# A change to a kernel

A Trainium2 kernel in Tile. Each change is traced through the code before it is run; then its result is given, and at the end why.

## The inputs

From the reference program:

~~~python
D_MODEL = 1024
BATCH = 1
SEQ = 512
DEPTH = 2
GRID_W = 64
CTX_LEN = 256
HEAD_DIM = 128
A_HEADS = 4
A_KV_HEADS = 2
B_HEADS = 4
B_KV_HEADS = 2
Q_WIDTH = (A_HEADS + B_HEADS) * HEAD_DIM
KV_WIDTH = 2 * (A_KV_HEADS + B_KV_HEADS) * HEAD_DIM
BLOCK = 128
WINDOW = 128
ROPE_THETA = 10000.0
FNET_GROUPS = 4
D_FF = 2816
CONV_W = 3
N_MOD = 6
N_ATTN_LAYERS = (DEPTH + 1) // 2
N_FOURIER_LAYERS = DEPTH // 2
EPS = 1e-6
kernel_name = "hybrid_dit_attn_fnet_convffn"
F32 = jnp.float32
_drawn_inputs = setup_inputs
def setup_inputs(seed: int = 0) -> dict:
    key = jax.random.key(seed)
    ks = jax.random.split(key, 17)
    def nrm(k, shape, scale):
        return jax.random.normal(k, shape, F32) * scale
    return {
        "x": nrm(ks[0], (BATCH, SEQ, D_MODEL), 1.0),
        "c": nrm(ks[1], (BATCH, D_MODEL), 1.0),
        "ctx": nrm(ks[2], (BATCH, CTX_LEN, D_MODEL), 1.0),
        "c_ctx": nrm(ks[3], (D_MODEL,), 1.0),
        "mod_w": nrm(ks[4], (DEPTH, D_MODEL, N_MOD * D_MODEL), 0.5 * D_MODEL ** -0.5),
        "mod_b": nrm(ks[5], (DEPTH, N_MOD * D_MODEL), 0.02),
        "norm_g": 1.0 + nrm(ks[6], (DEPTH, 4, D_MODEL), 0.02),
        "attn_w_in": nrm(ks[7], (N_ATTN_LAYERS, D_MODEL, Q_WIDTH + KV_WIDTH), D_MODEL ** -0.5),
        "attn_w_out": nrm(ks[8], (N_ATTN_LAYERS, Q_WIDTH, D_MODEL), Q_WIDTH ** -0.5),
        "q_norm_g": 1.0 + nrm(ks[9], (N_ATTN_LAYERS, HEAD_DIM), 0.02),
        "k_norm_g": 1.0 + nrm(ks[10], (N_ATTN_LAYERS, HEAD_DIM), 0.02),
        "sink": nrm(ks[11], (N_ATTN_LAYERS, B_HEADS), 0.5),
        "fourier_w_out": nrm(ks[12], (N_FOURIER_LAYERS, D_MODEL, D_MODEL), D_MODEL ** -0.5),
        "ffn_w_up": nrm(ks[13], (DEPTH, D_MODEL, 2 * D_FF), D_MODEL ** -0.5),
        "ffn_conv_w": nrm(ks[14], (DEPTH, CONV_W, 2 * D_FF), CONV_W ** -0.5),
        "ffn_conv_b": nrm(ks[15], (DEPTH, 2 * D_FF), 0.02),
        "ffn_w_down": nrm(ks[16], (DEPTH, D_FF, D_MODEL), D_FF ** -0.5),
    }
def setup_inputs(seed=0):
    import zlib
    import numpy as np
    out = dict(_drawn_inputs(seed))
    spreads = {}
    factors = {'norm_g': 3.229, 'q_norm_g': 8.0, 'k_norm_g': 8.0, 'sink': 64.0, 'ffn_conv_b': 5.395}
    for name, (base, spread) in spreads.items():
        noise = np.random.default_rng([zlib.crc32(name.encode()), seed]).standard_normal(out[name].shape)
        drawn = base * np.exp(spread * noise) if base else spread * noise
        out[name] = __import__('jax').numpy.asarray(drawn.astype(out[name].dtype))
    for name, factor in factors.items():
        out[name] = (out[name] * factor).astype(out[name].dtype)
    return out
~~~

## The kernel

This version passes the check below. Parts that the changes do not touch are left out, as marked.

~~~python
import math
from contextlib import ExitStack, contextmanager
import numpy as np
import concourse.bass as bass
import concourse.tile as tile
from concourse import mybir
from concourse._compat import with_exitstack
F32 = mybir.dt.float32
F32R = mybir.dt.float32r
BF16 = mybir.dt.bfloat16
I32 = mybir.dt.int32
AF = mybir.ActivationFunctionType
ALU = mybir.AluOpType
AX = mybir.AxisListType
PSUM = bass.MemoryType.PSUM
P = 128
D = 1024
KC = D // P
T = 512
TT = T // P
HT = T // 2
TC = 256
NK = TC + T
DFF = 2816
NF = DFF // P
HALVES = [(0, 14), (14, 8)]
NSKEW = 5
EPS = 1e-6
SCALE = P ** -0.5
NEG = -1e30
C_C, C_CC, C_MB, C_NG, C_CW, C_CB = 0, 8, 16, 112, 176, 440
C_SINK, C_QG, C_KG, C_ALL = 528, 532, 660, 788
K_ID, K_SEL, K_ALL = 0, 128, 640
@with_exitstack
def kernel_body(ctx: ExitStack, tc: tile.TileContext, a):
    nc = tc.nc
    V, S, G, PE, SY = nc.vector, nc.scalar, nc.gpsimd, nc.tensor, nc.sync
    cnt = [0]
    nbufs = {}
    def mk(pool, shape, dt=F32, tag=None, bufs=1):
        cnt[0] += 1
        n = nbufs.setdefault((id(pool), tag), (pool, bufs))[1]
        return pool.tile(shape, dt, tag=tag, name=f"{tag}_{cnt[0]}", bufs=n)
    @contextmanager
    def later(n):
        p = tc.cur_priority
        tc.cur_priority = p + n
        yield
        tc.cur_priority = p
    def f(ap):
        return ap.bitcast(F32)
    def mm3(out, ah, al, bh, bl, start, stop):
        PE.matmul(out, lhsT=ah, rhs=bh, start=start, stop=False)
        PE.matmul(out, lhsT=ah, rhs=bl, start=False, stop=False)
        PE.matmul(out, lhsT=al, rhs=bh, start=False, stop=stop)
    def split(h, l, src):
        S.copy(out=h, in_=src)
        V.tensor_tensor(out=l, in0=src, in1=f(h), op=ALU.subtract)
    cp = ctx.enter_context(tc.tile_pool(name="cp", bufs=1))
    wp = ctx.enter_context(tc.tile_pool(name="wp", bufs=1))
    def raw(shape, src):
        t = mk(wp, shape, F32, "raw", 3)
        SY.dma_start(out=t, in_=src)
        return t
    def wpair(shape):
        return mk(wp, shape, F32R, "wh", 4), mk(wp, shape, F32R, "wl", 4)
    cols = mk(cp, [P, C_ALL], F32, "cols")
    SY.dma_start(out=cols, in_=a["cols"])
    con = mk(cp, [P, K_ALL], F32, "con")
    xT = mk(cp, [P, KC, T], F32, "xT")
    yT = mk(cp, [P, KC, T], F32, "yT")
    hh = mk(cp, [P, KC, T], F32R, "hh")
    hl = mk(cp, [P, KC, T], F32R, "hl")
    ident = con[:, K_ID:K_ID + P]
    ones32 = mk(cp, [P, 32], F32, "ones32")
    V.memset(ones32, 1.0)
    mods = mk(cp, [P, 2, 6, KC], F32, "mods")
    der = mk(cp, [P, 2, 4, KC], F32, "der")
    scol = mk(cp, [P, 2, KC], F32, "scol")
    def ng(l, i):
        return cols[:, C_NG + (l * 4 + i) * KC:C_NG + (l * 4 + i + 1) * KC]
    def rsqrt(y, v, t):
        V.tensor_scalar(out=t.bitcast(I32), in0=v.bitcast(I32), scalar1=1, scalar2=None, op0=ALU.logical_shift_right)
        V.tensor_scalar(out=y.bitcast(I32), in0=t.bitcast(I32), scalar1=-1.0, scalar2=float(0x5F3759DF),
                        op0=ALU.mult, op1=ALU.add)
        for _ in range(3):
            V.tensor_tensor(out=t, in0=y, in1=y, op=ALU.mult)
            V.scalar_tensor_tensor(out=t, in0=t, scalar=-0.5, in1=v, op0=ALU.mult, op1=ALU.mult)
            V.scalar_tensor_tensor(out=y, in0=t, scalar=1.5, in1=y, op0=ALU.add, op1=ALU.mult)
    def stat_add(ps, sq, n, first, last):
        w = n // 4
        for j in range(4):
            PE.matmul(ps[32 * j:32 * j + 32, :w], lhsT=ones32, rhs=sq[:, j * w:(j + 1) * w], start=first, stop=last)
    def stat_bcast(ps, pps, n):
        w = n // 4
        v = mk(cp, [P, HT // 4], F32, "st_v", 2)[:, :w]
        t = mk(cp, [P, HT // 4], F32, "st_t", 2)[:, :w]
        r = mk(cp, [P, HT // 4], F32, "st_r", 2)[:, :w]
        V.tensor_scalar(out=v, in0=ps[:, :w], scalar1=1.0 / D, scalar2=EPS, op0=ALU.mult, op1=ALU.add)
        rsqrt(r, v, t)
        R = mk(pps, [P, T], F32, "misc", 2)
        for j in range(4):
            PE.matmul(R[:, j * w:(j + 1) * w], lhsT=con[:, K_SEL + j * P:K_SEL + (j + 1) * P], rhs=r,
                      start=True, stop=True)
        Rs = mk(cp, [P, HT], F32, "Rs", 3)
        S.copy(out=Rs[:, :n], in_=R[:, :n])
        return Rs[:, :n]
    def mod_one(h, l, src, am, bm, R):
        n = src.shape[-1]
        t = mk(cp, [P, HT], F32, "md_t", 2)[:, :n]
        V.scalar_tensor_tensor(out=t, in0=src, scalar=am, in1=R, op0=ALU.mult, op1=ALU.mult)
        S.activation(out=h, in_=t, func=AF.Identity, bias=bm, scale=1.0)
        V.scalar_tensor_tensor(out=l, in0=t, scalar=bm, in1=f(h), op0=ALU.add, op1=ALU.subtract)
    halves = [slice(0, HT), slice(HT, T)]
    class YStat:
        def __init__(self):
            self.acc = mk(cp, [P, T], F32, "acc", 1)
            self.n = [0, 0]
        def add(self, pps, src, hs):
            sl = slice(hs[0] * HT, (hs[-1] + 1) * HT)
            n = self.n[hs[0]]
# ... lines 122 to 135 left out
                stat_add(self.ps[h], sq[:, halves[h]], HT, False, True)
    def boundary(ys, h, l, gi, pps, nxt=None, out=None):
        hs = halves[h]
        R = stat_bcast(ys.ps[h], pps, HT)
        ps = mk(pps, [P, T], F32, "misc", 2) if nxt else None
        for k in range(KC):
            t = mk(cp, [P, HT], F32, "md_t", 2)
            V.scalar_tensor_tensor(out=t, in0=yT[:, k, hs], scalar=der[:, l, gi, k:k + 1], in1=R, op0=ALU.mult,
                                   op1=ALU.mult)
            (G if k % 2 else V).tensor_tensor(out=xT[:, k, hs], in0=xT[:, k, hs], in1=t, op=ALU.add)
            if nxt:
                sq = mk(cp, [P, T], F32, "sq", 2)
                S.activation(out=sq[:, :HT], in_=xT[:, k, hs], func=AF.Square)
                stat_add(ps, sq, HT, k == 0, k == KC - 1)
            elif k % 2:
                SY.dma_start(out=out[:, k - 1:k + 1, hs], in_=xT[:, k - 1:k + 1, hs])
        if nxt:
            R = stat_bcast(ps, pps, HT)
            am, bm = nxt
            for k in range(KC):
                mod_one(hh[:, k, hs], hl[:, k, hs], xT[:, k, hs], am[:, k:k + 1], bm[:, k:k + 1], R)
    def gemv_jobs(jobs, pps):
        for l, v in jobs:
            acc = mk(cp, [P, D], F32, "gacc", 1)
            for kk in range(4):
                w = raw([P, 2, D], a["mod_r"][l * 6 + v - 2, kk])
                for i in range(2):
                    k = 2 * kk + i
                    if k == 0:
                        V.tensor_scalar(out=acc, in0=w[:, i, :], scalar1=scol[:, 0, k:k + 1], scalar2=None,
                                        op0=ALU.mult)
                    else:
                        V.scalar_tensor_tensor(out=acc, in0=w[:, i, :], scalar=scol[:, 0, k:k + 1], in1=acc,
                                               op0=ALU.mult, op1=ALU.add)
                yield
            ps = mk(pps, [P, T], F32, "misc", 2)
            for j in range(4):
                PE.matmul(ps[32 * j:32 * j + 32, :256], lhsT=ones32, rhs=acc[:, j * 256:(j + 1) * 256], start=True,
                          stop=True)
            rs = mk(cp, [P, T], F32, "sq", 2)
            S.copy(out=rs[:, :256], in_=ps[:, :256])
            tp = mk(pps, [P, T], F32, "misc", 2)
            for b in range(2):
                PE.transpose(out=tp[:, b * P:(b + 1) * P], in_=rs[:, b * P:(b + 1) * P], identity=ident)
            mo = C_MB + l * 48 + v * KC
            V.tensor_tensor(out=mods[:, l, v, :].rearrange("p (j b) -> p j b", b=2),
                            in0=tp[:, :256].rearrange("p (b j r) -> p j b r", b=2, r=32)[:, :, :, 0],
                            in1=cols[:, mo:mo + KC].rearrange("p (j b) -> p j b", b=2), op=ALU.add)
            if v in (1, 4):
                V.scalar_tensor_tensor(out=der[:, l, v // 2, :], in0=mods[:, l, v, :], scalar=1.0, in1=ng(l, v // 2),
                                       op0=ALU.add, op1=ALU.mult)
            elif v in (2, 5):
                V.tensor_tensor(out=der[:, l, v // 2 + (v == 5), :], in0=mods[:, l, v, :],
                                in1=ng(l, v // 2 + (v == 5)), op=ALU.mult)
            yield
    def pump(it, n=1):
        with later(400):
            for _ in range(n):
                next(it, None)
    gem0 = None
    with ExitStack() as es:
        ap = es.enter_context(tc.tile_pool(name="ap", bufs=1, reuse_waits="tile"))
        Q = yT.rearrange("p a b -> p (a b)").rearrange("p (t d) -> p t d", d=D)
        K = mk(ap, [P, 6, T], F32, "K")
        Vv = mk(ap, [P, 6, T], F32, "V")
        qsc = mk(ap, [P, 4, TT], F32, "qsc")
        maskb = mk(ap, [P, 2, P], BF16, "maskb")
        identb = mk(ap, [P, P], BF16, "identb")
        with ExitStack() as e1:
            pj = e1.enter_context(tc.tile_pool(name="pj", bufs=1, reuse_waits="tile"))
            pps = e1.enter_context(tc.tile_pool(name="pps", bufs=1, space=PSUM, reuse_waits="tile"))
            rope = mk(pj, [P, 2, TT, P], F32, "rope")
            cT = mk(pj, [P, KC, TC], F32, "cT")
            for k in range(0, KC, 2):
                SY.dma_start(out=xT[:, k:k + 2, :], in_=a["xT"][:, k:k + 2, :])
            SY.dma_start(out=con, in_=a["con"])
            S.activation(out=scol, in_=cols[:, C_C:C_C + 16].rearrange("p (a b) -> p a b", a=2), func=AF.Silu)
            spad = mk(pj, [P, KC, 32], F32, "spad")
            V.memset(spad, 0.0)
            V.tensor_copy(out=spad[:, :, 0:2], in_=scol.rearrange("p a b -> p b a"))
            modc = mk(pj, [P, KC, 2, 2], F32, "modc")
            derc = mk(pj, [P, KC, 2], F32, "derc")
            def mod_tile(c):
                w = raw([P, KC, 256], a["mod_s"][c])
                ps = mk(pps, [P, T], F32, "misc", 2)
                for k in range(KC):
                    j = k % 4
                    PE.matmul(ps[32 * j:32 * j + 32, :256], lhsT=spad[:, k, :], rhs=w[:, k, :], start=k < 4,
                              stop=k >= 4)
                rs = mk(cp, [P, T], F32, "sq", 2)[:, :256]
                S.copy(out=rs, in_=ps[:, :256])
                tp = mk(pps, [P, T], F32, "misc", 2)
                for b in range(2):
                    PE.transpose(out=tp[:, b * P:(b + 1) * P], in_=rs[:, b * P:(b + 1) * P], identity=ident)
                md = modc[:, c, :, :]
                V.reduce_sum(out=md, in_=tp[:, :256].rearrange("p (b j r) -> p b r j", b=2, r=32)[:, :, 0:2, :],
                             axis=AX.X)
                V.tensor_tensor(out=md, in0=md, in1=cols[:, C_MB:C_MB + 16].rearrange("p (v k) -> p k v", v=2)[
                    :, c, :].unsqueeze(2).to_broadcast([P, 2, 2]), op=ALU.add)
                V.tensor_scalar(out=derc[:, c, :], in0=md[:, 1, :], scalar1=1.0, scalar2=ng(0, 0)[:, c:c + 1],
                                op0=ALU.add, op1=ALU.mult)
            def x_stats(src, n):
                ps = mk(pps, [P, T], F32, "misc", 2)
                for k in range(KC):
                    sq = mk(cp, [P, T], F32, "sq", 2)
                    S.activation(out=sq[:, :n], in_=src[:, k, :], func=AF.Square)
                    stat_add(ps, sq, n, k == 0, k == KC - 1)
                return stat_bcast(ps, pps, n)
            ch = mk(pj, [P, KC, TC], F32R, "ch")
            cl = mk(pj, [P, KC, TC], F32R, "cl")
            tiles = [(hh, hl, t, 2 + t) for t in range(TT)] + [(ch, cl, t, t) for t in range(2)]
            acc = [mk(pps, [P, T], F32, "mm", 6) for _ in tiles]
            Rx = [x_stats(xT[:, :, s], HT) for s in halves]
            rw = None
            wk_ = []
            for c in range(KC):
                mod_tile(c)
                if c == 0:
                    SY.dma_start(out=cT, in_=a["cT"])
                    Rc = x_stats(cT, TC)
                if c % 2 == 0:
                    rw = raw([P, 2, T], a["w_kva"][c // 2])
                    wh, wl = wpair([P, 2, T])
                    split(wh, wl, rw)
                for s, R in zip(halves, Rx):
                    mod_one(hh[:, c, s], hl[:, c, s], xT[:, c, s], derc[:, c, 0:1], modc[:, c, 0, 0:1], R)
                mod_one(ch[:, c, :], cl[:, c, :], cT[:, c, :], derc[:, c, 1:2], modc[:, c, 0, 1:2], Rc)
                for ps, (sh, sl, t, b) in zip(acc, tiles):
                    tk = slice(t * P, (t + 1) * P)
                    mm3(ps, sh[:, c, tk], sl[:, c, tk], wh[:, c % 2, :], wl[:, c % 2, :], c == 0, c == KC - 1)
            SY.dma_start(out=rope, in_=a["rope"])
            mask = mk(cp, [P, HT], F32, "md_t", 2).rearrange("p (a b) -> p a b", a=2)
            SY.dma_start(out=mask, in_=a["mask"])
            V.tensor_copy(out=maskb, in_=mask)
            V.tensor_copy(out=identb, in_=ident)
            def roped(dst, src, t0, gcol):
                n = src.shape[1]
                if gcol is not None:
                    g = mk(pj, [P, 2, 256], F32, "rp_g", 1)[:, :n, :]
                    V.tensor_tensor(out=g.rearrange("p t (h d) -> p (t h) d", d=P),
                                    in0=src.rearrange("p t (h d) -> p (t h) d", d=P),
                                    in1=cols[:, gcol:gcol + P].unsqueeze(1).to_broadcast([P, 2 * n, P]), op=ALU.mult)
                    src = g
                t2 = mk(pj, [P, 2, 256], F32, "rp_t", 1)[:, :n, :]
                sv = src.rearrange("p t (h s d) -> p t h s d", s=2, d=64)
                tv = t2.rearrange("p t (h s d) -> p t h s d", s=2, d=64)
                for s in range(2):
                    V.tensor_tensor(out=tv[:, :, :, s, :], in0=sv[:, :, :, 1 - s, :],
                                    in1=rope[:, 1, t0:t0 + n, s * 64:(s + 1) * 64].unsqueeze(2).to_broadcast(
                                        [P, n, 2, 64]), op=ALU.mult)
                d4 = dst.rearrange("p t (h d) -> p t h d", d=P)
                V.tensor_tensor(out=d4, in0=src.rearrange("p t (h d) -> p t h d", d=P),
                                in1=rope[:, 0, t0:t0 + n, :].unsqueeze(2).to_broadcast([P, n, 2, P]), op=ALU.mult)
                V.tensor_tensor(out=dst, in0=dst, in1=t2, op=ALU.add)
            def head_stats(ps, out):
                n = ps.shape[1] * 256
                sq = mk(cp, [P, T], F32, "sq", 2)
                S.activation(out=sq[:, :n].rearrange("p (t c) -> p t c", c=256), in_=ps, func=AF.Square)
                V.reduce_sum(out=out, in_=sq[:, :n].rearrange("p (a d) -> p a d", d=P), axis=AX.X)
# ... lines 295 to 300 left out
            def k_out(dst, src, t0, is_ctx, gcol):
                if not is_ctx:
                    roped(dst, src, t0, gcol)
                elif gcol is None:
                    S.copy(out=dst, in_=src)
                else:
                    V.tensor_tensor(out=dst.rearrange("p t (h d) -> p t h d", d=P),
                                    in0=src.rearrange("p t (h d) -> p t h d", d=P),
                                    in1=cols[:, gcol:gcol + P].unsqueeze(1).unsqueeze(1).to_broadcast(
                                        [P, src.shape[1], 2, P]), op=ALU.mult)
            for ps, (sh, sl, t, b) in zip(acc, tiles):
                S.copy(out=Vv[:, b, 0:256], in_=ps[:, 256:512])
                src = ps[:, 0:256].unsqueeze(1)
                head_stats(src, kst[:, b, :])
                k_out(K[:, b:b + 1, 0:256], src, t, sh is ch, C_KG)
            kv = kst.rearrange("p a b -> p (a b)")
            V.tensor_scalar(out=kv, in0=kv, scalar1=1.0 / P, scalar2=EPS, op0=ALU.mult, op1=ALU.add)
            rsqrt(krs, kv, ktm)
# ... lines 319 to 323 left out
            def group_weights(g):
# ... lines 325 to 330 left out
                return out
            def project(ws, sh, sl, t0):
                ps = mk(pps, [P, 2, 256], F32, "mm", 6)
                for i in range(2):
# ... lines 335 to 341 left out
            for g, kind in enumerate(["kb", "vb", "qa", "qa", "qb", "qb"]):
                ws = group_weights(g)
                for sh, sl, t0, kb in (blocks if kind[0] != "q" else blocks[:2]):
# ... lines 345 to 349 left out
                    else:
                        qi = g - 2
                        dst = Q[:, t0:t0 + 2, qi * 256:(qi + 1) * 256]
                        if kind == "qa":
                            head_stats(ps, qst[:, qi, t0:t0 + 2, :].rearrange("p a b -> p (a b)"))
                            roped(dst, ps, t0, C_QG)
                        else:
                            roped(dst, ps, t0, None)
                if g == 3:
# ... lines 359 to 364 left out
        with ExitStack() as e2:
            at = e2.enter_context(tc.tile_pool(name="at", bufs=1, reuse_waits="tile"))
            aps = e2.enter_context(tc.tile_pool(name="aps", bufs=1, space=PSUM, reuse_waits="tile"))
            class OnePs:
                def tile(self, shape, dt, tag, name, bufs):
                    return aps.tile(shape, dt, tag="tr", name=name, bufs=1)
            gem0 = gemv_jobs([(0, v) for v in (2, 3, 4, 5)], OnePs())
            def pv(head, Ps, vh, vl):
                is_a = head < 4
                po = mk(aps, [P, T], F32, "O", 1)
                for kt in range(6):
                    t = kt - 2
                    lo, hi = (0, 4) if is_a or kt < 2 else (max(0, t - 1), min(4, t + 2))
                    c0, c1 = lo * P, hi * P
                    pt = mk(aps, [P, T], F32, "PT", 2)
                    for j in range(lo, hi):
                        off = kt * P if is_a or kt < 2 else TC + (t - max(0, j - 1)) * P
                        PE.transpose(out=pt[:, j * P:(j + 1) * P], in_=Ps[j][:, off:off + P], identity=ident)
                    th = mk(at, [P, T], F32R, "th", 2)
                    tl = mk(at, [P, T], F32R, "tl", 2)
                    split(th[:, c0:c1], tl[:, c0:c1], pt[:, c0:c1])
                    mm3(po[:, c0:c1], vh[:, kt, :], vl[:, kt, :], th[:, c0:c1], tl[:, c0:c1], kt == 0, kt == 5)
                split(hh[:, head, :], hl[:, head, :], po)
            pend = None
            for kv in range(4):
                is_a = kv < 2
                c0 = kv * P
                kh, kl = wpair([P, NK])
                for b0, nb in ((0, 2), (2, 4)):
                    pt = mk(aps, [P, T], F32, "tr", 1)
                    for b in range(nb):
                        PE.transpose(out=pt[:, b * P:(b + 1) * P], in_=K[:, b0 + b, c0:c0 + P], identity=ident)
                    split(kh[:, b0 * P:(b0 + nb) * P], kl[:, b0 * P:(b0 + nb) * P], pt[:, :nb * P])
                vh, vl = wpair([P, 6, P])
                split(vh, vl, Vv[:, :, c0:c0 + P])
                for hq in range(2):
                    head = 2 * kv + hq
                    qh = mk(at, [P, T], F32R, "qh", 2)
                    ql = mk(at, [P, T], F32R, "ql", 2)
                    pt = mk(aps, [P, T], F32, "tr", 1)
                    for j in range(TT):
                        PE.transpose(out=pt[:, j * P:(j + 1) * P], in_=Q[:, j, head * P:(head + 1) * P],
                                     identity=ident)
                    split(qh, ql, pt)
                    Ps = []
                    for j in range(TT):
                        qs = slice(j * P, (j + 1) * P)
                        ps = mk(aps, [P, 1024], F32, "S", 2)
                        pr = mk(at, [P, NK], F32, "P", 6)
                        mx = mk(at, [P, 6], F32, "mx", 6)
                        if is_a:
                            for i in range(2):
# ... lines 417 to 439 left out
                        else:
                            sc = SCALE
                            sk = cols[:, C_SINK + head - 4:C_SINK + head - 3]
                            V.tensor_scalar(out=mx[:, 0:1], in0=mx[:, 0:1], scalar1=SCALE, scalar2=sk,
                                            op0=ALU.mult, op1=ALU.max)
                            V.tensor_scalar(out=mx[:, 1:2], in0=mx[:, 0:1], scalar1=-1.0, scalar2=None,
                                            op0=ALU.mult)
                        S.activation(out=pr[:, :n], in_=reg, func=AF.Exp, bias=mx[:, 1:2], scale=sc,
                                     accum_out=mx[:, 2:3])
                        if not is_a:
# ... lines 450 to 452 left out
                        G.tensor_scalar(out=pr[:, :n], in0=pr[:, :n], scalar1=mx[:, 4:5], scalar2=0.0,
                                        op0=ALU.mult, op1=ALU.add)
                        Ps.append(pr)
                    if pend is not None:
                        pv(*pend)
                    pump(gem0, 3)
                    pend = (head, Ps, vh, vl)
            pv(*pend)
            pump(gem0, 1000)
    pps = ctx.enter_context(tc.tile_pool(name="fps", bufs=1, space=PSUM, reuse_waits="tile"))
    n0 = (der[:, 0, 2, :], mods[:, 0, 3, :])
    n1 = (der[:, 1, 0, :], mods[:, 1, 0, :])
    n2 = (der[:, 1, 2, :], mods[:, 1, 3, :])
    def y_mm(pps, wts, movs, hs, start=True):
        ps = mk(pps, [P, T], F32, "mm", 6)
        sl = slice(hs[0] * HT, (hs[-1] + 1) * HT)
        n = len(wts)
        for i, ((wh, wl), (bh, bl)) in enumerate(zip(wts, movs)):
            mm3(ps[:, sl], wh, wl, bh[:, sl], bl[:, sl], i == 0, i == n - 1)
        return ps[:, sl], sl
    def out_proj(xp):
        ys = YStat()
        ws = {}
        O = [(hh[:, k, :], hl[:, k, :]) for k in range(KC)]
# ... lines 477 to 496 left out
    def ffn(l, xp, pre, mid, gem):
        ys = YStat()
        H = [(hh[:, k, :], hl[:, k, :]) for k in range(KC)]
        def up_weights(fi, i, r, extra):
# ... lines 501 to 505 left out
            return [(wh[:, k, :], wl[:, k, :]) for k in range(KC)]
        def up_mm(ps, w, sl):
            for k, ((wh, wl), (bh, bl)) in enumerate(zip(w, H)):
                mm3(ps[:, sl], wh, wl, bh[:, sl], bl[:, sl], k == 0, k == KC - 1)
# ... lines 510 to 541 left out
        for u, (fi, i, w, ps) in enumerate(first):
# ... lines 543 to 590 left out
    with ExitStack() as es:
        xp = es.enter_context(tc.tile_pool(name="xp", bufs=1, reuse_waits="tile"))
        ys = out_proj(xp)
        ys = ffn(0, xp, lambda: boundary(ys, 1, 0, 1, pps, n0), lambda y: boundary(y, 0, 0, 3, pps, n1),
                 gemv_jobs([(1, v) for v in range(6)], pps))
    with ExitStack() as es:
        up = es.enter_context(tc.tile_pool(name="up", bufs=1, reuse_waits="tile"))
        M1 = 258
        A = [mk(up, [P, 4, M1], F32R, "A%d" % i) for i in range(2)]
        B = [mk(up, [P, 4, 256], F32R, "B%d" % i) for i in range(2)]
        N = [mk(up, [4, M1], F32R, "N%d" % i) for i in range(2)]
        zs = ExitStack()
        zp = zs.enter_context(tc.tile_pool(name="zp", bufs=1, reuse_waits="tile"))
# ... lines 604 to 606 left out
        for dst, name in ((ft, "dft_c"), (ct, "dft_lc"), (st, "dft_ls")):
            r = raw(list(dst[0].shape), a[name])
            split(dst[0], dst[1], r)
        Z = [mk(zp, [P, TT, 4, M1], F32R, "Z%d" % i) for i in range(2)]
        boundary(ys, 1, 0, 3, pps, n1)
        for t in range(TT):
            ts_ = slice(t * P, (t + 1) * P)
            for g in range(4):
# ... lines 615 to 618 left out
                split(Z[0][:, t, g, :], Z[1][:, t, g, :], ps[:, :M1])
        def over_tokens(dst, sl, tab, n):
            ps = mk(pps, [P, T], F32, "mm", 6)
            m = dst[0].shape[0]
# ... lines 623 to 631 left out
        wk = es.enter_context(tc.tile_pool(name="wk", bufs=1, reuse_waits="tile"))
        ys = YStat()
# ... lines 634 to 658 left out
    with ExitStack() as es:
        xp = es.enter_context(tc.tile_pool(name="xp", bufs=1, reuse_waits="tile"))
        y1 = ys
        boundary(y1, 0, 1, 1, pps, n2)
        ys = ffn(1, xp, lambda: boundary(y1, 1, 1, 1, pps, n2),
                 lambda y: boundary(y, 0, 1, 3, pps, None, a["out"]), None)
        boundary(ys, 1, 1, 3, pps, None, a["out"])
def _constants():
    con = np.zeros((P, K_ALL), np.float32)
    con[:, K_ID:K_ID + P] = np.eye(P)
    for j in range(4):
        con[32 * j, K_SEL + j * P:K_SEL + (j + 1) * P] = 1.0
    q = np.arange(P)[:, None]
    s = np.arange(P)[None, :]
    mask = np.stack([np.where(s >= q, 0.0, NEG), np.where(s <= q, 0.0, NEG)], 1).astype(np.float32)
# ... lines 674 to 692 left out
def _layout(i):
    def colv(v):
        return np.asarray(v).reshape(-1, P).T
    perm = np.arange(P).reshape(2, 2, 32).transpose(1, 0, 2).reshape(P)
    rep = [np.broadcast_to(np.asarray(i[n]).reshape(1, -1)[:, p], (P, len(p)))
           for n, p in (("sink", np.arange(4)), ("q_norm_g", perm), ("k_norm_g", perm))]
    cols = np.concatenate([colv(i["c"]), colv(i["c_ctx"]), colv(i["mod_b"]), colv(i["norm_g"]),
                           colv(i["ffn_conv_w"]), colv(i["ffn_conv_b"])] + rep, 1)
    def chan(v):
        return v.T.reshape(KC, P, -1).transpose(1, 0, 2)
    w_in = i["attn_w_in"][0]
    hp = np.concatenate([perm, P + perm])
    def rows(cidx):
        return w_in[:, cidx].reshape(KC, P, -1)
    kva = rows(np.concatenate([1024 + hp, 1280 + np.arange(256)])).reshape(4, 2, P, T).transpose(0, 2, 1, 3)
    wi = [rows(c).transpose(1, 0, 2) for c in
          [1536 + hp, 1792 + np.arange(256), hp, 256 + hp, 512 + hp, 768 + hp]]
    mw = i["mod_w"].reshape(2, KC, P, 6, KC, P)
    mod_s = mw[0, :, :, 0:2].transpose(3, 1, 0, 2, 4).reshape(KC, P, KC, 256)
    mr = i["mod_w"].reshape(2, 4, 2, P, 6, D).transpose(0, 4, 1, 3, 2, 5).reshape(12, 4, P, 2, D)
    w_out = i["attn_w_out"][0].reshape(KC, P, 4, 256).transpose(2, 1, 0, 3)
    w_up = i["ffn_w_up"].reshape(2, KC, P, 2, NF, P).transpose(0, 4, 2, 3, 1, 5)
    wd = i["ffn_w_down"].reshape(2, NF, P, KC, P)
    out = {}
# ... lines 717 to 719 left out
    lo = wf[:, :P]
    hi = np.concatenate([np.zeros((4, 1, D), np.float32), wf[:, :P:-1]], 1)
    w_f = np.stack([lo, hi], 1).reshape(4, 2, P, KC, P).transpose(3, 2, 0, 1, 4)
    out.update(cols=cols, xT=chan(i["x"][0]), cT=chan(i["ctx"][0]), mod_s=mod_s, mod_r=mr[2:], w_kva=kva, w_in=np.stack(wi),
               w_out=w_out, w_up=w_up, w_f=w_f, w_ny=wf[:, P])
    return out
def kernel(**inputs):
    import concourse.bacc as bacc
    from concourse.bass_utils import run_bass_kernel_spmd
    nc = bacc.Bacc("TRN2", target_bir_lowering=False, num_devices=1)
    arrays = {**_layout({k: np.asarray(v) for k, v in inputs.items()}), **_constants()}
    arrays = {"in_" + k: np.ascontiguousarray(v) for k, v in arrays.items()}
    a = {}
    for n, v in arrays.items():
        a[n[3:]] = nc.dram_tensor(n, v.shape, mybir.dt.from_np(v.dtype), kind="ExternalInput").ap()
    a["out"] = nc.dram_tensor("out_xT", (P, KC, T), F32, kind="ExternalOutput").ap()
    with tile.TileContext(nc) as tc:
        kernel_body(tc, a)
    r = run_bass_kernel_spmd(nc, [arrays], core_ids=[0])
    o = r.results[0]["out_xT"]
    return np.ascontiguousarray(o.transpose(1, 0, 2).reshape(D, T).T).reshape(1, T, D)
~~~

## The check

Each version is built for the chip and then run in the instruction-level simulator with its race detector on. The run must end, and the outputs must be finite and agree with the reference within bounds. A version can fail by a data race, a semaphore race, a deadlock, NaN or inf, wrong values, a read of memory that it has not written, or a refusal by the build. The simulator fills memory that was never written with NaN and refuses most reads of bytes that still belong to an earlier tile. Tile gives a tile its slot at its first write; tiles of one tag take their slots in the order in which the code first writes them, while other ready work may be reordered; a deadlock over slots is found when the kernel is built. The race detector takes semaphore waits and drains, with what follows from them, as order. Queue order serves between TensorE's matmuls and transposes, except in the row-tile case below; on another engine it does not order a compute instruction's write after an earlier compute instruction's read, whatever the distance. It also counts as data races, when nothing orders them, two engines on one PSUM bank and 32-partition quadrant, reads included; two matmuls from different row tiles of one tiling mode into one bank and quadrant; and two Pool instructions in which different Q7 cores both read or both write the same 16 partitions, the cores being counted from each operand's start partition. A wait on an engine's compute instruction covers its earlier compute instructions. Most reads of SBUF or PSUM bytes last written under another tensor's name are refused, padding included.

## Change 1, to the kernel above

~~~diff
--- before.py
+++ after.py
@@ -29,7 +29,7 @@
 SCALE = P ** -0.5
 NEG = -1e30
 C_C, C_CC, C_MB, C_NG, C_CW, C_CB = 0, 8, 16, 112, 176, 440
-C_SINK, C_QG, C_KG, C_ALL = 528, 532, 660, 788
+C_SINK, C_ALL = 528, 532
 K_ID, K_SEL, K_ALL = 0, 128, 640
 @with_exitstack
 def kernel_body(ctx: ExitStack, tc: tile.TileContext, a):
@@ -91,20 +91,20 @@
         w = n // 4
         for j in range(4):
             PE.matmul(ps[32 * j:32 * j + 32, :w], lhsT=ones32, rhs=sq[:, j * w:(j + 1) * w], start=first, stop=last)
-    def stat_bcast(ps, pps, n):
+    def stat_bcast(ps, pps, n, pool=None, tag="misc"):
         w = n // 4
-        v = mk(cp, [P, HT // 4], F32, "st_v", 2)[:, :w]
-        t = mk(cp, [P, HT // 4], F32, "st_t", 2)[:, :w]
-        r = mk(cp, [P, HT // 4], F32, "st_r", 2)[:, :w]
+        v, t, r = (mk(pool if w > HT // 4 else cp, [P, w], F32, "st_%s%d" % (c, w), 2 - (w > HT // 4)) for c in "vtr")
         V.tensor_scalar(out=v, in0=ps[:, :w], scalar1=1.0 / D, scalar2=EPS, op0=ALU.mult, op1=ALU.add)
         rsqrt(r, v, t)
-        R = mk(pps, [P, T], F32, "misc", 2)
+        R = mk(pps, [P, T], F32, tag, 2)
         for j in range(4):
-            PE.matmul(R[:, j * w:(j + 1) * w], lhsT=con[:, K_SEL + j * P:K_SEL + (j + 1) * P], rhs=r,
-                      start=True, stop=True)
-        Rs = mk(cp, [P, HT], F32, "Rs", 3)
-        S.copy(out=Rs[:, :n], in_=R[:, :n])
-        return Rs[:, :n]
+            PE.matmul(R[:, j * w:(j + 1) * w], lhsT=con[:, K_SEL + j * P:K_SEL + (j + 1) * P], rhs=r, start=True,
+                      stop=True)
+        out = []
+        for o in range(0, n, HT):
+            out.append(mk(cp, [P, HT], F32, "Rs", 3))
+            S.copy(out=out[-1], in_=R[:, o:o + HT])
+        return out
     def mod_one(h, l, src, am, bm, R):
         n = src.shape[-1]
         t = mk(cp, [P, HT], F32, "md_t", 2)[:, :n]
@@ -136,7 +136,7 @@
                 stat_add(self.ps[h], sq[:, halves[h]], HT, False, True)
     def boundary(ys, h, l, gi, pps, nxt=None, out=None):
         hs = halves[h]
-        R = stat_bcast(ys.ps[h], pps, HT)
+        R, = stat_bcast(ys.ps[h], pps, HT)
         ps = mk(pps, [P, T], F32, "misc", 2) if nxt else None
         for k in range(KC):
             t = mk(cp, [P, HT], F32, "md_t", 2)
@@ -150,15 +150,22 @@
             elif k % 2:
                 SY.dma_start(out=out[:, k - 1:k + 1, hs], in_=xT[:, k - 1:k + 1, hs])
         if nxt:
-            R = stat_bcast(ps, pps, HT)
+            R, = stat_bcast(ps, pps, HT)
             am, bm = nxt
             for k in range(KC):
                 mod_one(hh[:, k, hs], hl[:, k, hs], xT[:, k, hs], am[:, k:k + 1], bm[:, k:k + 1], R)
+    def derive(l, v):
+        if v in (1, 4):
+            V.scalar_tensor_tensor(out=der[:, l, v // 2, :], in0=mods[:, l, v, :], scalar=1.0, in1=ng(l, v // 2),
+                                   op0=ALU.add, op1=ALU.mult)
+        elif v in (2, 5):
+            n = v // 2 + (v == 5)
+            V.tensor_tensor(out=der[:, l, n, :], in0=mods[:, l, v, :], in1=ng(l, n), op=ALU.mult)
     def gemv_jobs(jobs, pps):
         for l, v in jobs:
             acc = mk(cp, [P, D], F32, "gacc", 1)
             for kk in range(4):
-                w = raw([P, 2, D], a["mod_r"][l * 6 + v - 2, kk])
+                w = raw([P, 2, D], a["mod_r"][v, kk])
                 for i in range(2):
                     k = 2 * kk + i
                     if k == 0:
@@ -181,18 +188,33 @@
             V.tensor_tensor(out=mods[:, l, v, :].rearrange("p (j b) -> p j b", b=2),
                             in0=tp[:, :256].rearrange("p (b j r) -> p j b r", b=2, r=32)[:, :, :, 0],
                             in1=cols[:, mo:mo + KC].rearrange("p (j b) -> p j b", b=2), op=ALU.add)
-            if v in (1, 4):
-                V.scalar_tensor_tensor(out=der[:, l, v // 2, :], in0=mods[:, l, v, :], scalar=1.0, in1=ng(l, v // 2),
-                                       op0=ALU.add, op1=ALU.mult)
-            elif v in (2, 5):
-                V.tensor_tensor(out=der[:, l, v // 2 + (v == 5), :], in0=mods[:, l, v, :],
-                                in1=ng(l, v // 2 + (v == 5)), op=ALU.mult)
+            derive(l, v)
+            yield
+    def gemv_pe(pps):
+        for j in range(2):
+            ps = mk(pps, [P, T], F32, "gm", 1)
+            for k in range(KC):
+                w = raw([P, 2048], a["mod_p"][j, k])
+                for q in range(4):
+                    PE.matmul(ps[32 * q:32 * q + 32, :], lhsT=spad[:, k, :], rhs=w[:, q * T:(q + 1) * T],
+                              start=k == 0, stop=k == KC - 1)
+                yield
+            rs = mk(cp, [P, T], F32, "sq", 2)
+            S.copy(out=rs, in_=ps)
+            tp = mk(pps, [P, T], F32, "gm", 1)
+            for b in range(4):
+                PE.transpose(out=tp[:, b * P:(b + 1) * P], in_=rs[:, b * P:(b + 1) * P], identity=ident)
+            V.tensor_tensor(out=mods[:, 0, 2 * j + 2:2 * j + 4, :].rearrange("p v k -> p (v k)").rearrange(
+                                "p (j b) -> p j b", b=4),
+                            in0=tp.rearrange("p (b j r) -> p j b r", b=4, r=32)[:, :, :, 0],
+                            in1=cols[:, C_MB + 16 * j + 16:C_MB + 16 * j + 32].rearrange("p (j b) -> p j b", b=4),
+                            op=ALU.add)
+            for v in (2 * j + 2, 2 * j + 3):
+                derive(0, v)
             yield
     def pump(it, n=1):
-        with later(400):
-            for _ in range(n):
-                next(it, None)
-    gem0 = None
+        for _ in range(n):
+            next(it, None)
     with ExitStack() as es:
         ap = es.enter_context(tc.tile_pool(name="ap", bufs=1, reuse_waits="tile"))
         Q = yT.rearrange("p a b -> p (a b)").rearrange("p (t d) -> p t d", d=D)
@@ -201,69 +223,119 @@
         qsc = mk(ap, [P, 4, TT], F32, "qsc")
         maskb = mk(ap, [P, 2, P], BF16, "maskb")
         identb = mk(ap, [P, P], BF16, "identb")
+        nsink = mk(ap, [P, 4], F32, "nsink")
         with ExitStack() as e1:
             pj = e1.enter_context(tc.tile_pool(name="pj", bufs=1, reuse_waits="tile"))
             pps = e1.enter_context(tc.tile_pool(name="pps", bufs=1, space=PSUM, reuse_waits="tile"))
             rope = mk(pj, [P, 2, TT, P], F32, "rope")
+            gqk = mk(pj, [P, 2 * P], F32, "gqk")
             cT = mk(pj, [P, KC, TC], F32, "cT")
-            for k in range(0, KC, 2):
-                SY.dma_start(out=xT[:, k:k + 2, :], in_=a["xT"][:, k:k + 2, :])
-            SY.dma_start(out=con, in_=a["con"])
+            hold = [None, None] + [v.rearrange("p a b -> p (a b)")[:, :2048].rearrange("p (k n) -> p k n", n=256)
+                                   for v in (yT[:, 0:4, :], yT[:, 4:8, :], K, Vv)] + [None, None]
+            tails = [v.rearrange("p a b -> p (a b)")[:, 2048:].rearrange("p (k n) -> p k n", n=256) for v in (K, Vv)]
+            def load_mod(c):
+                if c == KC - 1:
+                    for i in range(2):
+                        SY.dma_start(out=tails[i], in_=a["mod_s"][c, :, 4 * i:4 * i + 4, :])
+                    return
+                if hold[c] is None:
+                    hold[c] = raw([P, KC, 256], a["mod_s"][c])
+                else:
+                    SY.dma_start(out=hold[c], in_=a["mod_s"][c])
+            kva = {}
+            def load_kva(c):
+                kva[c] = raw([P, 2, T], a["w_kva"][c])
+            for o, s in enumerate(halves):
+                for k in range(0, KC, 4):
+                    SY.dma_start(out=xT[:, k:k + 4, s], in_=a["xT"][:, o, k:k + 4, :])
+                if o == 0:
+                    SY.dma_start(out=con, in_=a["con"])
+                    load_mod(0)
+            load_kva(0)
+            load_mod(1)
+            for k in range(0, KC, 4):
+                SY.dma_start(out=cT[:, k:k + 4, :], in_=a["cT"][:, k:k + 4, :])
+            for c in range(2, KC):
+                load_mod(c)
+                if c % 2 == 0:
+                    load_kva(c // 2)
             S.activation(out=scol, in_=cols[:, C_C:C_C + 16].rearrange("p (a b) -> p a b", a=2), func=AF.Silu)
-            spad = mk(pj, [P, KC, 32], F32, "spad")
+            spad = mk(ap, [P, KC, 32], F32, "spad")
             V.memset(spad, 0.0)
             V.tensor_copy(out=spad[:, :, 0:2], in_=scol.rearrange("p a b -> p b a"))
             modc = mk(pj, [P, KC, 2, 2], F32, "modc")
             derc = mk(pj, [P, KC, 2], F32, "derc")
             def mod_tile(c):
-                w = raw([P, KC, 256], a["mod_s"][c])
+                w = [tails[k // 4][:, k % 4, :] if c == KC - 1 else hold[c][:, k, :] for k in range(KC)]
                 ps = mk(pps, [P, T], F32, "misc", 2)
                 for k in range(KC):
                     j = k % 4
-                    PE.matmul(ps[32 * j:32 * j + 32, :256], lhsT=spad[:, k, :], rhs=w[:, k, :], start=k < 4,
+                    PE.matmul(ps[32 * j:32 * j + 32, :256], lhsT=spad[:, k, :], rhs=w[k], start=k < 4,
                               stop=k >= 4)
                 rs = mk(cp, [P, T], F32, "sq", 2)[:, :256]
                 S.copy(out=rs, in_=ps[:, :256])
-                tp = mk(pps, [P, T], F32, "misc", 2)
                 for b in range(2):
-                    PE.transpose(out=tp[:, b * P:(b + 1) * P], in_=rs[:, b * P:(b + 1) * P], identity=ident)
+                    PE.transpose(out=ps[:, (b + 2) * P:(b + 3) * P], in_=rs[:, b * P:(b + 1) * P], identity=ident)
                 md = modc[:, c, :, :]
-                V.reduce_sum(out=md, in_=tp[:, :256].rearrange("p (b j r) -> p b r j", b=2, r=32)[:, :, 0:2, :],
+                V.reduce_sum(out=md, in_=ps[:, 256:].rearrange("p (b j r) -> p b r j", b=2, r=32)[:, :, 0:2, :],
                              axis=AX.X)
                 V.tensor_tensor(out=md, in0=md, in1=cols[:, C_MB:C_MB + 16].rearrange("p (v k) -> p k v", v=2)[
                     :, c, :].unsqueeze(2).to_broadcast([P, 2, 2]), op=ALU.add)
                 V.tensor_scalar(out=derc[:, c, :], in0=md[:, 1, :], scalar1=1.0, scalar2=ng(0, 0)[:, c:c + 1],
                                 op0=ALU.add, op1=ALU.mult)
             def x_stats(src, n):
-                ps = mk(pps, [P, T], F32, "misc", 2)
+                ps = mk(pps, [P, T], F32, "mm", 6)
                 for k in range(KC):
-                    sq = mk(cp, [P, T], F32, "sq", 2)
-                    S.activation(out=sq[:, :n], in_=src[:, k, :], func=AF.Square)
+                    sq = mk(pj, [P, T], F32, "sqx", 2)
+                    if k % 2:
+                        V.tensor_tensor(out=sq[:, :n], in0=src[:, k, :], in1=src[:, k, :], op=ALU.mult)
+                    else:
+                        S.activation(out=sq[:, :n], in_=src[:, k, :], func=AF.Square)
                     stat_add(ps, sq, n, k == 0, k == KC - 1)
-                return stat_bcast(ps, pps, n)
+                return stat_bcast(ps, pps, n, pj, "mm")[0]
             ch = mk(pj, [P, KC, TC], F32R, "ch")
             cl = mk(pj, [P, KC, TC], F32R, "cl")
             tiles = [(hh, hl, t, 2 + t) for t in range(TT)] + [(ch, cl, t, t) for t in range(2)]
-            acc = [mk(pps, [P, T], F32, "mm", 6) for _ in tiles]
-            Rx = [x_stats(xT[:, :, s], HT) for s in halves]
-            rw = None
-            wk_ = []
-            for c in range(KC):
+            sets = [(hh, hl, xT, halves[0]), (hh, hl, xT, halves[1]), (ch, cl, cT, slice(0, TC))]
+            Rs = {}
+            kw = {}
+            acc = [None] * 6
+            def feed(c, i):
+                dh, dl, src, s = sets[i]
+                j = i // 2
+                mod_one(dh[:, c, s], dl[:, c, s], src[:, c, s], derc[:, c, j:j + 1], modc[:, c, 0, j:j + 1], Rs[i])
+                wh, wl = kw[c // 2]
+                for n in range(2 * i, 2 * i + 2):
+                    if c == 0:
+                        acc[n] = mk(pps, [P, T], F32, "mm", 6)
+                    sh, sl, t, b = tiles[n]
+                    tk = slice(t * P, (t + 1) * P)
+                    mm3(acc[n], sh[:, c, tk], sl[:, c, tk], wh[:, c % 2, :], wl[:, c % 2, :], c == 0, c == KC - 1)
+            def step(c):
                 mod_tile(c)
-                if c == 0:
-                    SY.dma_start(out=cT, in_=a["cT"])
-                    Rc = x_stats(cT, TC)
                 if c % 2 == 0:
-                    rw = raw([P, 2, T], a["w_kva"][c // 2])
-                    wh, wl = wpair([P, 2, T])
-                    split(wh, wl, rw)
-                for s, R in zip(halves, Rx):
-                    mod_one(hh[:, c, s], hl[:, c, s], xT[:, c, s], derc[:, c, 0:1], modc[:, c, 0, 0:1], R)
-                mod_one(ch[:, c, :], cl[:, c, :], cT[:, c, :], derc[:, c, 1:2], modc[:, c, 0, 1:2], Rc)
-                for ps, (sh, sl, t, b) in zip(acc, tiles):
-                    tk = slice(t * P, (t + 1) * P)
-                    mm3(ps, sh[:, c, tk], sl[:, c, tk], wh[:, c % 2, :], wl[:, c % 2, :], c == 0, c == KC - 1)
+                    kw[c // 2] = wpair([P, 2, T])
+                    split(*kw[c // 2], kva[c // 2])
+            Rs[0] = x_stats(xT[:, :, halves[0]], HT)
+            step(0)
+            feed(0, 0)
+            Rs[1] = x_stats(xT[:, :, halves[1]], HT)
+            step(1)
+            feed(1, 0)
+            feed(0, 1)
+            feed(1, 1)
+            Rs[2] = x_stats(cT, TC)
+            step(2)
+            feed(2, 0)
+            feed(2, 1)
+            for c in range(3):
+                feed(c, 2)
+            for c in range(3, KC):
+                step(c)
+                for i in range(3):
+                    feed(c, i)
             SY.dma_start(out=rope, in_=a["rope"])
+            SY.dma_start(out=gqk, in_=a["gqk"])
             mask = mk(cp, [P, HT], F32, "md_t", 2).rearrange("p (a b) -> p a b", a=2)
             SY.dma_start(out=mask, in_=a["mask"])
             V.tensor_copy(out=maskb, in_=mask)
@@ -271,10 +343,10 @@
             def roped(dst, src, t0, gcol):
                 n = src.shape[1]
                 if gcol is not None:
-                    g = mk(pj, [P, 2, 256], F32, "rp_g", 1)[:, :n, :]
+                    g = mk(pj, [P, 2, 256], F32, "sqx", 2)[:, :n, :]
                     V.tensor_tensor(out=g.rearrange("p t (h d) -> p (t h) d", d=P),
                                     in0=src.rearrange("p t (h d) -> p (t h) d", d=P),
-                                    in1=cols[:, gcol:gcol + P].unsqueeze(1).to_broadcast([P, 2 * n, P]), op=ALU.mult)
+                                    in1=gqk[:, gcol:gcol + P].unsqueeze(1).to_broadcast([P, 2 * n, P]), op=ALU.mult)
                     src = g
                 t2 = mk(pj, [P, 2, 256], F32, "rp_t", 1)[:, :n, :]
                 sv = src.rearrange("p t (h s d) -> p t h s d", s=2, d=64)
@@ -306,13 +378,13 @@
                 else:
                     V.tensor_tensor(out=dst.rearrange("p t (h d) -> p t h d", d=P),
                                     in0=src.rearrange("p t (h d) -> p t h d", d=P),
-                                    in1=cols[:, gcol:gcol + P].unsqueeze(1).unsqueeze(1).to_broadcast(
+                                    in1=gqk[:, gcol:gcol + P].unsqueeze(1).unsqueeze(1).to_broadcast(
                                         [P, src.shape[1], 2, P]), op=ALU.mult)
             for ps, (sh, sl, t, b) in zip(acc, tiles):
                 S.copy(out=Vv[:, b, 0:256], in_=ps[:, 256:512])
                 src = ps[:, 0:256].unsqueeze(1)
                 head_stats(src, kst[:, b, :])
-                k_out(K[:, b:b + 1, 0:256], src, t, sh is ch, C_KG)
+                k_out(K[:, b:b + 1, 0:256], src, t, sh is ch, P)
             kv = kst.rearrange("p a b -> p (a b)")
             V.tensor_scalar(out=kv, in0=kv, scalar1=1.0 / P, scalar2=EPS, op0=ALU.mult, op1=ALU.add)
             rsqrt(krs, kv, ktm)
@@ -352,7 +424,7 @@
                         dst = Q[:, t0:t0 + 2, qi * 256:(qi + 1) * 256]
                         if kind == "qa":
                             head_stats(ps, qst[:, qi, t0:t0 + 2, :].rearrange("p a b -> p (a b)"))
-                            roped(dst, ps, t0, C_QG)
+                            roped(dst, ps, t0, 0)
                         else:
                             roped(dst, ps, t0, None)
                 if g == 3:
@@ -365,10 +437,7 @@
         with ExitStack() as e2:
             at = e2.enter_context(tc.tile_pool(name="at", bufs=1, reuse_waits="tile"))
             aps = e2.enter_context(tc.tile_pool(name="aps", bufs=1, space=PSUM, reuse_waits="tile"))
-            class OnePs:
-                def tile(self, shape, dt, tag, name, bufs):
-                    return aps.tile(shape, dt, tag="tr", name=name, bufs=1)
-            gem0 = gemv_jobs([(0, v) for v in (2, 3, 4, 5)], OnePs())
+            gem0 = gemv_pe(aps)
             def pv(head, Ps, vh, vl):
                 is_a = head < 4
                 po = mk(aps, [P, T], F32, "O", 1)
@@ -383,15 +452,18 @@
                     th = mk(at, [P, T], F32R, "th", 2)
                     tl = mk(at, [P, T], F32R, "tl", 2)
                     split(th[:, c0:c1], tl[:, c0:c1], pt[:, c0:c1])
+                    yield
                     mm3(po[:, c0:c1], vh[:, kt, :], vl[:, kt, :], th[:, c0:c1], tl[:, c0:c1], kt == 0, kt == 5)
                 split(hh[:, head, :], hl[:, head, :], po)
-            pend = None
+                yield
+            V.tensor_scalar(out=nsink, in0=cols[:, C_SINK:C_SINK + 4], scalar1=-1.0, scalar2=None, op0=ALU.mult)
+            pend = iter(())
             for kv in range(4):
                 is_a = kv < 2
                 c0 = kv * P
                 kh, kl = wpair([P, NK])
                 for b0, nb in ((0, 2), (2, 4)):
-                    pt = mk(aps, [P, T], F32, "tr", 1)
+                    pt = mk(aps, [P, T], F32, "PT", 2)
                     for b in range(nb):
                         PE.transpose(out=pt[:, b * P:(b + 1) * P], in_=K[:, b0 + b, c0:c0 + P], identity=ident)
                     split(kh[:, b0 * P:(b0 + nb) * P], kl[:, b0 * P:(b0 + nb) * P], pt[:, :nb * P])
@@ -399,9 +471,9 @@
                 split(vh, vl, Vv[:, :, c0:c0 + P])
                 for hq in range(2):
                     head = 2 * kv + hq
-                    qh = mk(at, [P, T], F32R, "qh", 2)
-                    ql = mk(at, [P, T], F32R, "ql", 2)
-                    pt = mk(aps, [P, T], F32, "tr", 1)
+                    qh = mk(at, [P, T], F32R, "qh", 1)
+                    ql = mk(at, [P, T], F32R, "ql", 1)
+                    pt = mk(aps, [P, T], F32, "PT", 2)
                     for j in range(TT):
                         PE.transpose(out=pt[:, j * P:(j + 1) * P], in_=Q[:, j, head * P:(head + 1) * P],
                                      identity=ident)
@@ -410,7 +482,7 @@
                     for j in range(TT):
                         qs = slice(j * P, (j + 1) * P)
                         ps = mk(aps, [P, 1024], F32, "S", 2)
-                        pr = mk(at, [P, NK], F32, "P", 6)
+                        pr = mk(at, [P, NK], F32, "P", 8)
                         mx = mk(at, [P, 6], F32, "mx", 6)
                         if is_a:
                             for i in range(2):
@@ -440,10 +512,8 @@
                         else:
                             sc = SCALE
                             sk = cols[:, C_SINK + head - 4:C_SINK + head - 3]
-                            V.tensor_scalar(out=mx[:, 0:1], in0=mx[:, 0:1], scalar1=SCALE, scalar2=sk,
-                                            op0=ALU.mult, op1=ALU.max)
-                            V.tensor_scalar(out=mx[:, 1:2], in0=mx[:, 0:1], scalar1=-1.0, scalar2=None,
-                                            op0=ALU.mult)
+                            V.tensor_scalar(out=mx[:, 1:2], in0=mx[:, 0:1], scalar1=-SCALE,
+                                            scalar2=nsink[:, head - 4:head - 3], op0=ALU.mult, op1=ALU.min)
                         S.activation(out=pr[:, :n], in_=reg, func=AF.Exp, bias=mx[:, 1:2], scale=sc,
                                      accum_out=mx[:, 2:3])
                         if not is_a:
@@ -453,11 +523,10 @@
                         G.tensor_scalar(out=pr[:, :n], in0=pr[:, :n], scalar1=mx[:, 4:5], scalar2=0.0,
                                         op0=ALU.mult, op1=ALU.add)
                         Ps.append(pr)
-                    if pend is not None:
-                        pv(*pend)
-                    pump(gem0, 3)
-                    pend = (head, Ps, vh, vl)
-            pv(*pend)
+                        pump(pend, (1, 2, 2, 2)[j])
+                    pump(gem0, 2)
+                    pend = pv(head, Ps, vh, vl)
+            pump(pend, 10)
             pump(gem0, 1000)
     pps = ctx.enter_context(tc.tile_pool(name="fps", bufs=1, space=PSUM, reuse_waits="tile"))
     n0 = (der[:, 0, 2, :], mods[:, 0, 3, :])
@@ -697,7 +766,7 @@
     rep = [np.broadcast_to(np.asarray(i[n]).reshape(1, -1)[:, p], (P, len(p)))
            for n, p in (("sink", np.arange(4)), ("q_norm_g", perm), ("k_norm_g", perm))]
     cols = np.concatenate([colv(i["c"]), colv(i["c_ctx"]), colv(i["mod_b"]), colv(i["norm_g"]),
-                           colv(i["ffn_conv_w"]), colv(i["ffn_conv_b"])] + rep, 1)
+                           colv(i["ffn_conv_w"]), colv(i["ffn_conv_b"])] + rep[:1], 1)
     def chan(v):
         return v.T.reshape(KC, P, -1).transpose(1, 0, 2)
     w_in = i["attn_w_in"][0]
@@ -710,6 +779,7 @@
     mw = i["mod_w"].reshape(2, KC, P, 6, KC, P)
     mod_s = mw[0, :, :, 0:2].transpose(3, 1, 0, 2, 4).reshape(KC, P, KC, 256)
     mr = i["mod_w"].reshape(2, 4, 2, P, 6, D).transpose(0, 4, 1, 3, 2, 5).reshape(12, 4, P, 2, D)
+    mod_p = i["mod_w"][0].reshape(KC, P, 3, 2048)[:, :, 1:].transpose(2, 0, 1, 3)
     w_out = i["attn_w_out"][0].reshape(KC, P, 4, 256).transpose(2, 1, 0, 3)
     w_up = i["ffn_w_up"].reshape(2, KC, P, 2, NF, P).transpose(0, 4, 2, 3, 1, 5)
     wd = i["ffn_w_down"].reshape(2, NF, P, KC, P)
@@ -720,7 +790,7 @@
     lo = wf[:, :P]
     hi = np.concatenate([np.zeros((4, 1, D), np.float32), wf[:, :P:-1]], 1)
     w_f = np.stack([lo, hi], 1).reshape(4, 2, P, KC, P).transpose(3, 2, 0, 1, 4)
-    out.update(cols=cols, xT=chan(i["x"][0]), cT=chan(i["ctx"][0]), mod_s=mod_s, mod_r=mr[2:], w_kva=kva, w_in=np.stack(wi),
+    out.update(cols=cols, gqk=np.concatenate(rep[1:], 1), xT=chan(i["x"][0]).reshape(P, KC, 2, HT).transpose(0, 2, 1, 3), cT=chan(i["ctx"][0]), mod_s=mod_s, mod_r=mr[6:], mod_p=mod_p, w_kva=kva, w_in=np.stack(wi),
                w_out=w_out, w_up=w_up, w_f=w_f, w_ny=wf[:, P])
     return out
 def kernel(**inputs):
~~~

### Trace

1. Hunks in order.
- `C_ALL` drops to 532; the gains move to a new input `gqk`.
- `stat_bcast` takes a `tag` and returns a list of "Rs" tiles; `boundary` unpacks one.
- `derive` is factored out; `gemv_jobs` reads `mod_r[v, kk]`; new `gemv_pe` uses PSUM tag "gm"; `pump` loses `later`.
- Prologue: `nsink`, `gqk`; `mod_s` is parked in `yT`, `K`, `Vv`; all loads are issued up front through "raw" (3 slots); `spad` moves to `ap`; `mod_tile` transposes into its own bank; `x_stats` uses "mm" and "sqx"; `acc` is allocated inside `feed`; the order is interleaved.
- `roped` and `k_out` read `gqk`; `g` takes tag "sqx".
- Attention: `pv` becomes a generator; "tr" becomes "PT"; `qh`/`ql` 1 slot; "P" 8 slots; the B-head bias is one op.
- Layout: `xT` by halves, `mod_r=mr[6:]`, `mod_p`.

2. PSUM tag "mm" in `pps`. The first `mk` with this tag is `ps = mk(pps, [P, T], F32, "mm", 6)` in `x_stats`, so `nbufs` holds 6, also for `R` with `tag="mm"`. With "misc" at 2 that makes 8 banks. First writes in code order:
- ps0, R0 (stats, half 0), then acc0, acc1 in `feed(0, 0)`.
- ps1, R1, then acc2, acc3 in `feed(0, 1)`.
- ps2, R2: four acc tiles are live, so two slots remain, taken from ps1 and R1, whose readers need nothing later.
- acc4, acc5 in `feed(0, 2)` take the slots of ps2 and R2. ps2 is freed by `V.tensor_scalar(out=v, ...)` and R2 by `S.copy(out=out[-1], ...)`, both ahead of `mod_one`.

The peak is 6 live tiles, which fits. "Rs" has 3 slots for Rs[0..2].

3. SBUF tag "raw", 3 slots. Writes in order: mod0, kva0, mod1, kva1 (after c=2), kva2 (after c=4), mod6 (`hold[6]` is None), kva3; mod7 goes to `tails`. Can a waiting load block the reader that frees its slot?
- kva1 needs a free slot; mod0 is freed by `mod_tile(0)`, which needs `cols` and mod0, both loaded earlier, and `spad`, which is made on ACT and DVE from `cols`.
- kva2 takes the slot of kva0, freed by `split` in `step(0)`.
- mod6 takes that of mod1, freed by `mod_tile(1)`.
- kva3 takes that of kva1, freed in `step(2)`; mod2 in `yT[:, 0:4, :]` was loaded before kva1.

Every releasing reader depends only on loads earlier in the SP queue, so no cycle forms. "wh"/"wl" have 4 slots for kw0..kw3.

4. Parked weights. `yT[:, 0:4, :]` is 2048 floats, viewed [P, 8, 256]. `K` and `Vv` are 6·512 = 3072 floats: the first 2048 hold mod4 and mod5, the last 1024 hold four k-slices each of mod7. `tails[k // 4][:, k % 4, :]` matches `mod_s[c, :, 4*i:4*i+4, :]`. The bytes are written by DMA under the tile's own name. The later writes `S.copy(out=Vv[:, b, 0:256], ...)`, `k_out(K...)` and `Q` are to the same tiles, so the tile access history orders them after the matmul reads. They also depend on `acc` finishing at c=7.

5. `mod_tile` in one bank. The matmuls write columns 0:256 per quadrant with `start=k < 4`. `S.copy(out=rs, ...)` reads them; the transposes consume `rs`, so they follow the copy, and write columns 256:512. `V.reduce_sum` reads those after the transposes. The chain PE, ACT, PE, DVE is serial by data. A transpose clearing the bank's bits does no harm, since the accumulation has ended.

6. `x_stats` and feeds. w = 64 = `HT // 4`, so `w > HT // 4` is false and the tiles come from `cp` with 2 slots; `n = HT` gives one list entry. `stat_add` reads only `sq[:, :256]`, which is written. In `feed`, `j = i // 2` is 0, 0, 1, as before. `feed(1, 0)` uses `kw[0]` at `c % 2 = 1`; `feed(2, 0)` uses `kw[1]` from `step(2)`. Each acc sees c = 0..7 in ascending order: set 2 gets 0, 1, 2 and then 3..7. The DRAM `xT` is [P, 2, KC, HT], and `a["xT"][:, o, k:k+4, :]` matches `xT[:, k:k+4, s]`.

7. `gqk`. `rep[1:]` is the q gain then the k gain, so offsets 0 and P are right, and `gcol is not None` holds for 0. The "sqx" tile `g` is 512 floats, the tag's size, and is read within the same `roped` call.

8. Modulation vectors. `mr[6:]` is layer 1 and the only remaining caller uses `(1, v)`, v = 0..5. `mod_p[j, k]` covers columns 2048(j+1) onward, that is v = 2j+2, 2j+3. Quadrant q holds columns q·512.., with row 0 from `spad[:, k, 0]`, the silu of c. After the transposes, `tp[p, b*128 + 32q]` is column q·512 + b·128 + p, chunk 4q+b. The output view `(j b)` with b=4 gives the same chunk. The bias starts at `C_MB + 16j + 16`, which is v·8 for v = 2j+2. "gm" has one slot: `ps` is freed by `S.copy(out=rs, in_=ps)` before `tp` is written. The generator has 18 yields: 16 in the head loop, the rest in `pump(gem0, 1000)`. `spad` lives in `ap`, still open.

9. `aps` banks: O 1, PT 2, S 2×2, gm 1, total 8.

10. `pv` as a generator has 7 yields, and (1, 2, 2, 2) sums to 7, so each pending head completes, with `split(hh[:, head, :], ...)` before the seventh yield. Two heads of "P" are live, 8 tiles in 8 slots. Head h+1 reuses the tiles of head h−1, already fully read. "wh" holds kh, vh of two kv groups; kv+2 reuses them after the last `pv` on them has been written. The "PT" tiles are each read by `split` at once. After `split`, `qh` with one slot is read only by the score matmuls, whose lines are left out.

11. B-head bias. min(−SCALE·m, −sink) equals −max(SCALE·m, sink), so `mx[:, 1:2]` is unchanged. But `mx[:, 0:1]` now keeps the raw maximum. Lines 450 to 452, which form the sink term, are left out, so their use of column 0 or 1 cannot be checked. `sk` is still defined for them.

12. SBUF. Changes per partition: `cols` −1 KiB, `gqk` +1 KiB, "sqx" +4 KiB, "rp_g" −2 KiB; in attention "P" +6 KiB, `qh`/`ql` −4 KiB, `spad` +1 KiB. `raw([P, 2048])` is 8 KiB, the tag's existing size. Growth is about 2 KiB before attention and about 2 KiB in attention, and the total cannot be formed from the printed lines.

13. Weighing. No fault follows from the printed lines. The open risks, in order met, are SBUF space at build, a slot cycle in the up-front loads, and the unseen sink lines. The riskiest new access is acc4/acc5 claiming the last two "mm" banks, closed by `S.copy(out=out[-1], in_=R[:, o:o + HT])`, which frees R2 before `feed(0, 2)`. The forecast is a pass.

Verdict before the run: it passes the check (chance of passing: 66 in 100).

### Result

The version passed the check.

## Why change 1 passed

A near version failed with a data race:

~~~text
PsumBankConflict: PSUM bank conflict (core 0): PE WRITE(mm_43_189) and the earlier PE WRITE(mm_43_189) both use PSUM bank 5, partitions 0-31, and nothing orders them: the earlier instruction is PE instruction #41 and engine PE is only synchronized with PE instructions through #32. PSUM collision: two Tensor Engine matmuls from different row tiles (stationary operands at SBUF partitions 0 and 32, tiling mode 32x128) write the same PSUM bank quadrant (partitions 0-127 and 0-127) without ordering. The PE array runs different row tiles of one tiling mode concurrently; on trn2 this is NRT error 1004 (PSUM_COLLISION) at 4 or more fp32 columns per matmul and silently wrong sums at 1-2 columns.
[cut]
~~~

From that version to this one (the hunks that bear on the fault; 8 others are left out):

~~~diff
--- before.py
+++ after.py
@@ -30,6 +30,6 @@
 NEG = -1e30
 C_C, C_CC, C_MB, C_NG, C_CW, C_CB = 0, 8, 16, 112, 176, 440
-C_SINK, C_QG, C_KG, C_ALL = 528, 532, 660, 788
-K_ID, K_SEL, K_ALL = 0, 128, 256
+C_SINK, C_ALL = 528, 532
+K_ID, K_SEL, K_ALL = 0, 128, 640
 @with_exitstack
 def kernel_body(ctx: ExitStack, tc: tile.TileContext, a):
@@ -99,6 +99,6 @@
         R = mk(pps, [P, T], F32, tag, 2)
         for j in range(4):
-            q = slice(32 * j, 32 * j + 32)
-            PE.matmul(R[:, j * w:(j + 1) * w], lhsT=con[q, K_SEL:K_SEL + P], rhs=r[q, :], start=True, stop=True)
+            PE.matmul(R[:, j * w:(j + 1) * w], lhsT=con[:, K_SEL + j * P:K_SEL + (j + 1) * P], rhs=r, start=True,
+                      stop=True)
         out = []
         for o in range(0, n, HT):
@@ -734,5 +736,6 @@
     con = np.zeros((P, K_ALL), np.float32)
     con[:, K_ID:K_ID + P] = np.eye(P)
-    con[::32, K_SEL:K_SEL + P] = 1.0
+    for j in range(4):
+        con[32 * j, K_SEL + j * P:K_SEL + (j + 1) * P] = 1.0
     q = np.arange(P)[:, None]
     s = np.arange(P)[None, :]
~~~

The narrowest place is the broadcast in `stat_bcast`: four matmuls, j = 0..3, write 64 columns each of one PSUM tile `R`, a single bank, with no data dependence between them. The deciding rule is stated in the message and in the Trainium skill page "PSUM — Partial Sum Buffer", which agree: two TensorE writes from different row tiles of one tiling mode into one bank and quadrant collide, so queue order is not enough.

The passing version keeps `lhsT=con[:, K_SEL + j * P:K_SEL + (j + 1) * P], rhs=r`, as the original kernel did. Both operands span all 128 partitions, so all four matmuls use the same row tile and TensorE queue order serves. Row 32j is picked by the data, `con[32 * j, ...] = 1.0`, which needs `K_ALL` = 640.

The near version cut `K_ALL` to 256 and used `lhsT=con[q, K_SEL:K_SEL + P], rhs=r[q, :]` with `q = slice(32 * j, 32 * j + 32)`. That gives 32-row tiles, each writing partitions 0-127. The message's stationary partitions 0 and 32 match j = 0 and j = 1. `mm_43_189` is likely `R` of the first `x_stats`, and #32 is likely the last of its 8 × 4 `stat_add` matmuls. At 4 or more columns per matmul (the printed calls give 64) the message gives error 1004 on trn2; not run on a chip.

The trace in hindsight. Steps 2 and 3 decided the forecast: six "mm" banks suffice and the "raw" loads form no slot cycle. No step tested the row-tile rule on the four matmuls into `R`, the place where the near version broke; step 6 checked only widths and slots there.

Step 1 is false in "all loads are issued up front through "raw"": seven use "raw", mod2 to mod5 and mod7 go to `yT`, `K` and `Vv`, and `rope`, `gqk` and `mask` load after the feeds.

Steps 10 (`qh` readers) and 11 (sink term) rested on left-out lines; step 12 formed no total. The pass settles SBUF space and slot cycles at the build, and the sink values in the simulator only.

To carry over. Where several matmuls write one PSUM tile, compare the start partition and partition count of `lhsT` and `rhs`: 32-row slices at different starts are different row tiles and, where they write one bank and quadrant in one tiling mode, need separate banks or quadrants or an explicit order, while full 128-partition operands with a selector matrix are covered by queue order.
